# A change to a kernel

A Trainium2 kernel in Tile. Each change is traced through the code before it is run; then its result is given, and at the end why.

## The inputs

From the reference program:

~~~python
D_MODEL = 1024
BATCH = 1
SEQ = 256
DEPTH = 2
MIX_WIDTH = D_MODEL
M_HEADS = 4
M_HEAD_DIM = (MIX_WIDTH // 2) // M_HEADS
M_WIDTH = M_HEADS * M_HEAD_DIM
A_HEADS = 8
A_HEAD_DIM = (MIX_WIDTH - M_WIDTH) // A_HEADS
A_WIDTH = A_HEADS * A_HEAD_DIM
D_FF = 4 * D_MODEL
CONV_WIDTH = 5
M_CHUNK = 64
DILATED_PATTERNS = ((128, 1), (512, 4), (2048, 16))
BAND_BLOCK = 64
ROPE_THETA = 10000.0
NORM_EPS = 1e-6
NEG_INF = -1e30
IN_SPLITS = (M_WIDTH, M_WIDTH, M_WIDTH, M_WIDTH, 2 * M_HEADS, 2 * M_HEADS, A_WIDTH, A_WIDTH, A_WIDTH)
IN_WIDTH = 4 * M_WIDTH + 4 * M_HEADS + 3 * A_WIDTH
MIX_WIDTH_2 = D_MODEL
GM_HEADS = 4
GM_WIDTH = MIX_WIDTH_2 // 2
GM_HEAD_DIM = GM_WIDTH // GM_HEADS
GM_CHUNK = 128
GLA_HEADS = 4
GLA_WIDTH = MIX_WIDTH_2 - GM_WIDTH
GLA_DV = GLA_WIDTH // GLA_HEADS
GLA_KEY_WIDTH = GLA_WIDTH // 2
GLA_DK = GLA_KEY_WIDTH // GLA_HEADS
GLA_GATE_RANK = 16
GLA_TAU = 16.0
GLA_CHUNK = 64
D_FF_2 = 2816
N_EXPERTS = 8
TOP_K = 2
D_FF_EXPERT = 3584
def setup_inputs(seed=0):
    out = dict(first_inputs(seed))
    for name, value in second_inputs(seed + 1).items():
        if name != "x":
            out[name + "_2"] = value
    return out
def setup_inputs(seed=0):
    import zlib
    import numpy as np
    out = dict(_drawn_inputs(seed))
    spreads = {}
    factors = {'gate_i_b': 8.0,
     'head_norm_g': 3.349,
     'gm_ln_g_2': 2.943,
     'gm_ln_b_2': 8.0,
     'gla_ba_2': 3.503}
    for name, (base, spread) in spreads.items():
        noise = np.random.default_rng([zlib.crc32(name.encode()), seed]).standard_normal(out[name].shape)
        drawn = base * np.exp(spread * noise) if base else spread * noise
        out[name] = __import__('jax').numpy.asarray(drawn.astype(out[name].dtype))
    for name, factor in factors.items():
        out[name] = (out[name] * factor).astype(out[name].dtype)
    return out
~~~

## The kernel

This version passes the check below. Parts that the changes do not touch are left out, as marked.

~~~python
from contextlib import ExitStack, contextmanager, nullcontext
import numpy as np
import concourse.bacc as bacc
import concourse.bass as bass
import concourse.tile as tile
from concourse import mybir
from concourse.bass_utils import run_bass_kernel_spmd
F32 = mybir.dt.float32
F32R = mybir.dt.float32r
BF16 = mybir.dt.bfloat16
I32 = mybir.dt.int32
AF = mybir.ActivationFunctionType
OP = mybir.AluOpType
AX = mybir.AxisListType
P = 128
D = 1024
SEQ = 256
BIG = float(2.0 ** 99)
class Env:
    pass
def shape_constants():
    c = {}
# ... lines 23 to 43 left out
    same = (i[:, None] // 64) == (i[None, :] // 64)
# ... lines 45 to 62 left out
RANKS = (-1, 0, 6, 1, 5, 2, 4, 3)
WIN = (1024, 0, 512, 2064, 2576, 3088, 1536)
DENSE = (512, 256, 512, 512, 512, 512)
DENSE_AT = tuple(sum(DENSE[:f]) for f in range(len(DENSE)))
def units(w, rows, cols):
    out = []
    for r, m in rows:
        for c, n in cols:
            b = w[..., r:r + m, c:c + n]
            b = b.reshape(*w.shape[:-2], m // P, P, n)
            out.append(np.moveaxis(b, -3, -2).reshape(*w.shape[:-2], P, m // P * n))
    return np.ascontiguousarray(np.stack(out, axis=-3))
def every(n, step=512):
    return [(i, step) for i in range(0, n, step)]
# ... lines 77 to 124 left out
def setup(nc, tc, I, stack):
    E = Env()
    E.nc, E.tc, E.I = nc, tc, I
    pool = lambda name, bufs=1, **k: stack.enter_context(tc.tile_pool(name=name, bufs=bufs, **k))
    E.cp = pool("cp")
    E.wp = pool("wp")
    E.xp = pool("xp")
    E.ps = pool("ps", 4, space=bass.MemoryType.PSUM)
    E.X = [E.xp.tile([P, D], F32, name=f"X{b}", tag=f"X{b}") for b in range(2)]
    E.xx = E.xp.tile([P, 8, 2, 2, P], F32R, name="xx")
    E.xh, E.xl = (E.xx[:, :, i].rearrange("p k b t -> p b k t") for i in range(2))
    E.yh = E.xp.tile([P, 8, SEQ], F32R, name="yh")
    E.yl = E.xp.tile([P, 8, SEQ], F32R, name="yl")
    E.ident = E.cp.tile([P, P], F32, name="ident")
    nc.scalar.dma_start(E.ident, I["c_ident"])
    E.nhalf = E.cp.tile([P, 8], F32, name="nhalf")
    nc.gpsimd.memset(E.nhalf, -0.5)
    early = E.cp.tile([P, 8], F32, name="early")
    nc.scalar.activation(early, E.nhalf, AF.Square)
    E.uid = E.nraw = 0
    E.st = {}
    E.extra, E.pieces, E.fetched, E.ready = None, 4, [], []
    return E
def mm_tile(E, tag="mm", shape=(P, 512)):
    E.uid += 1
    return E.ps.tile(list(shape), F32, tag=tag, name=f"{tag}{E.uid}")
def raw_tile(E):
    E.uid += 1
    E.nraw += 1
    pool, tag, bufs = (E.extra, "rawx", 3) if E.extra is not None and E.nraw % 7 >= 4 else (E.wp, "raw", 4)
    return pool.tile([P, 4, 512], F32, tag=tag, bufs=bufs, name=f"raw{E.uid}")
def fetch_unit(E, src, k, n):
    raw = raw_tile(E).rearrange("p a b -> p (a b)")[:, 0:k * n]
    E.nc.sync.dma_start(raw, src)
    return raw
def parts_of(E, r, k, n):
    E.uid += 1
    hi = E.wp.tile([P, 4 * 512], F32R, tag="hi", bufs=4, name=f"hi{E.uid}")
    lo = E.wp.tile([P, 4 * 512], F32R, tag="lo", bufs=4, name=f"lo{E.uid}")
    step = max(1, k // E.pieces) * n
    for c in range(0, k * n, step):
        E.last = split_parts(E, r[:, c:c + step], hi[:, c:c + step], lo[:, c:c + step])
    return tuple(x[:, 0:k * n].rearrange("p (k n) -> p k n", k=k) for x in (hi, lo))
def load_unit(E, src, k, n):
    if E.ready:
        return E.ready.pop(0)
    return parts_of(E, E.fetched.pop(0) if E.fetched else fetch_unit(E, src, k, n), k, n)
def in_order(E, yes=True):
    return E.tc.manual_schedule(engines={E.nc.vector.engine, E.nc.scalar.engine}) if yes else nullcontext()
@contextmanager
def behind(E, ins):
    with ExitStack() as s:
        for i in ins:
            s.enter_context(E.tc.issue_after(i.ins))
        yield
def mm3(E, out, ah, al, wh, wl, start, stop):
    nc = E.nc
    nc.tensor.matmul(out, lhsT=ah, rhs=wh, start=start, stop=False)
    nc.tensor.matmul(out, lhsT=ah, rhs=wl, start=False, stop=False)
    nc.tensor.matmul(out, lhsT=al, rhs=wh, start=False, stop=stop)
def project(E, cols, ah, al, tag="acc", nblk=2):
    for _ in project_steps(E, cols, ah, al, tag, nblk):
        pass
def project_steps(E, cols, ah, al, tag="acc", nblk=2, fine=False):
    units = [[load_unit(E, w[u], 4, n) for u in range(2)] for w, n, _ in cols]
    for b in range(nblk):
        outs = []
        for (_, n, evac), un in zip(cols, units):
# ... lines 193 to 201 left out
        if b == 0 and nblk == 2 and not fine:
            yield
            for (_, _, evac), out in zip(cols, outs):
                evac(0, out)
def project_T(E, w, n, evac, tag="acc"):
    nc = E.nc
    units = [load_unit(E, w[u], 4, n) for u in range(2)]
    for j in range(n // P):
        out = mm_tile(E, tag)
        f = slice(P * j, P * j + P)
        for k in range(8):
            wh, wl = (a[:, k % 4, f] for a in units[k // 4])
            nc.tensor.matmul(out, lhsT=wh, rhs=E.xx[:, k].rearrange("p a b t -> p (a b t)"), start=k == 0, stop=False)
            nc.tensor.matmul(out[:, 0:256], lhsT=wl, rhs=E.xh[:, :, k, :], start=False, stop=k == 7)
        evac(j, out[:, 0:256], out[:, 256:512])
def both(E, out, a, b):
    return E.nc.vector.tensor_tensor(out, a, b, op=OP.add)
def split_T(E, src, nchunk, hi, lo, scale=None):
    nc = E.nc
    pt = mm_tile(E)
# ... lines 222 to 226 left out
        nc.vector.tensor_tensor(lo, v, hi.bitcast(F32), op=OP.subtract)
# ... lines 228 to 234 left out
def rsqrt(E, pool, v, n, name):
    E.uid += 1
    r = pool.tile([P, n], F32, tag=name, bufs=2, name=f"{name}{E.uid}")
    E.root = E.nc.gpsimd.tensor_tensor(r, v, E.nhalf[:, 0:n], op=OP.pow)
    return r
def rms_scale(E, pool, x, name):
    nc = E.nc
    E.uid += 1
    sq = pool.tile([P, D], BF16, tag="sq", bufs=1, name=f"sq{E.uid}")
    ss = pool.tile([P, 1], F32, tag="ss", bufs=4, name=f"ss{E.uid}")
    nc.scalar.activation(sq, x, AF.Square, scale=1.0 / 32.0, accum_out=ss)
    v = pool.tile([P, 1], F32, tag="sv", bufs=4, name=f"sv{E.uid}")
    nc.vector.tensor_scalar(v, ss, 1e-6, None, OP.add)
    return rsqrt(E, pool, v, 1, name)
def first_setup(E, pool):
    nc, I = E.nc, E.I
    F = Env()
    F.p = pool
    t = lambda name, shape, dt=F32: pool.tile(list(shape), dt, name=name, tag=name)
# ... lines 254 to 274 left out
def first_constants(E, F):
    nc, I, pool = E.nc, E.I, F.p
    gsel = pool.tile([P, 8], F32, tag="gsel0", name="gsel0")
    mm = pool.tile([P, 512], F32, tag="tmp", bufs=5, name="mm0")
    for dst, src in ((F.rope, "rope"), (F.nbias, "nbias"), (gsel, "gsel"), (mm, "mmask")):
        nc.sync.dma_start(dst, I["c_" + src])
    with behind(E, [E.root]):
        for dst, src in ((F.gsel, gsel), (F.mmask, mm), (F.identr, E.ident)):
            nc.gpsimd.tensor_copy(dst, src)
def rev(a, n):
    return bass.AP(tensor=a.tensor, offset=a.offset + n - 1, ap=[a.ap[0], [-1, n]])
def first_norm(E, F, l, b, r=None):
# ... lines 287 to 291 left out
    for h in range(2):
        E.uid += 1
        u = p.tile([P, 512], F32, tag="tmp", bufs=5, name=f"nx{E.uid}")
# ... lines 295 to 298 left out
def first_layer(E, F, l, then, begin):
    nc, I, p = E.nc, E.I, F.p
    X = E.X
    def t(tag, shape, dt=F32, bufs=1):
        E.uid += 1
        return p.tile(list(shape), dt, tag=tag, bufs=bufs, name=f"{tag}_{E.uid}")
# ... lines 305 to 311 left out
    def ev_v(b, ps):
        nc.scalar.activation(F.va[b][:, :, 0:P], ps.rearrange("p (h d) -> p h d", h=4), AF.Copy)
    yield from project_steps(E, [(w_in(1024), 512, ev_v)], E.xh, E.xl)
    def conv_part(i):
        def evac(j, a, b):
            m = mT[i][:, j, 2:258]
            nc.scalar.activation(m, a, AF.Copy)
            both(E, m, m, b)
        return evac
# ... lines 321 to 339 left out
    def ev_gates(j, a, b):
        nc.scalar.activation(gs, a, AF.Identity, bias=gb)
        both(E, gs, gs, b)
# ... lines 343 to 374 left out
    def ev_rope(i):
        def evac(b, ps):
# ... lines 377 to 380 left out
            uv, wv = u.rearrange("p (h d) -> p h d", d=64), w.rearrange("p (h d) -> p h d", d=64)
            bc = lambda o, n: F.rope[:, b, o:o + n].unsqueeze(1).to_broadcast([P, 8, n])
            nc.vector.tensor_tensor(uv, sv, bc(0, 64), op=OP.mult)
            nc.gpsimd.tensor_tensor(wv[:, :, 0:32], sv[:, :, 32:64], bc(64, 32), op=OP.mult)
# ... lines 385 to 391 left out
    def turn(i, b, u):
        pt = mm_tile(E)
        for c in range(4):
            nc.tensor.transpose(pt[:, c * P:(c + 1) * P], u[:, c * P:(c + 1) * P], E.ident)
        nc.scalar.activation(qkT[i][:, :, P * b:P * b + P], pt.rearrange("p (c t) -> p c t", t=P), AF.Copy)
    conv(0)
    project(E, [(w_in(2064), 512, ev_rope(0))], E.xh, E.xl)
    conv(1)
    av = [t(f"av{b}", [P, 512]) for b in range(2)]
    def ev_av(b, ps):
        nc.scalar.activation(av[b], ps, AF.Copy)
    project(E, [(w_in(2576), 512, ev_rope(1))], E.xh, E.xl)
    project(E, [(w_in(3088), 512, ev_av)], E.xh, E.xl)
# ... lines 405 to 408 left out
    def mlstm_weights(h):
        S = mm_tile(E, "acc")
# ... lines 411 to 414 left out
        for d in range(2):
            W = mm_tile(E)
# ... lines 417 to 421 left out
            e = t("w1", [P, 384], bufs=10)
            cut = 256 if d == 0 else P
            r = 32 * d + h
            nc.scalar.activation(e[:, 0:cut], W[:, 0:cut], AF.Exp, bias=cT[:, 0, r:r + 1])
# ... lines 426 to 429 left out
    def mlstm_out(h, pw):
        for b in range(2):
            N = mm_tile(E, "acc")
            nv = N[:, 0:258].rearrange("p (d f) -> p d f", d=2)
            for d in range(2):
                if d == 0:
                    parts = [(0, pw[0][:, P:256])] if b == 0 else [(0, pw[0][:, 0:P]), (1, pw[0][:, 256:384])]
                else:
                    parts = [(0, pw[1][:, 0:P]), (1, pw[1][:, 256:384])] if b == 0 else [(1, pw[1][:, P:256])]
                for j, (k, a) in enumerate(parts):
                    nc.tensor.matmul(nv[:, d, :], lhsT=a, rhs=F.va[k][:, h, :], start=j == 0, stop=j == len(parts) - 1)
            dn = t("dn", [P, 2], bufs=2)
# ... lines 442 to 448 left out
            junk = t("junk", [P, P], BF16, bufs=2)
            nc.scalar.activation(junk, hh, AF.Square, scale=2.0 / np.sqrt(128.0), accum_out=hs[b][:, h:h + 1])
    att = {}
    def attend(b, h):
        if h == 0:
            att[b] = (mm_tile(E, "acc"), t("al", [P, 8], bufs=2))
        r = 64 * (h % 2)
        ps = mm_tile(E)
        nc.tensor.matmul(ps[:, 0:256], lhsT=qkT[0][r:r + 64, h // 2, P * b:P * b + P], rhs=qkT[1][r:r + 64, h // 2, :],
                         start=True, stop=True)
        e, nm = t("w1", [P, 384], bufs=10)[:, 0:256], t("anm", [P, 1], bufs=4)
        nc.vector.tensor_tensor_reduce(e, ps[:, 0:256], F.nbias[:, b, :], 1.0, BIG, OP.add, OP.min, nm)
        nc.scalar.activation(e, e, AF.Exp, bias=nm, scale=-1.0, accum_out=att[b][1][:, h:h + 1])
        return b, h, ps, e
    def attend_out(b, h, ps, e):
        o = att[b][0]
        for k in range(2):
            nc.tensor.transpose(ps[:, 256 + P * k:256 + P * k + P], e[:, P * k:P * k + P], E.ident)
        eT = t("w1", [P, 384], bufs=10)[:, 0:256]
        nc.scalar.activation(eT, ps[:, 256:512], AF.Copy)
        for k in range(2):
            nc.tensor.matmul(o[:, 64 * h:64 * h + 64], lhsT=eT[:, P * k:P * k + P], rhs=av[k][:, 64 * h:64 * h + 64],
                             start=k == 0, stop=k == 1)
        if h == 7:
            attend_end(b)
    def attend_end(b):
        o, lt = att[b]
        rl = t("arl", [P, 8], bufs=2)
        nc.vector.reciprocal(rl, lt)
        oa = t("tmp", [P, 512], bufs=5)
        nc.vector.tensor_tensor(oa.rearrange("p (h d) -> p h d", d=64), o.rearrange("p (h d) -> p h d", d=64),
                                rl.unsqueeze(2).to_broadcast([P, 8, 64]), op=OP.mult)
        split_T(E, oa, 4, E.yh[:, 4:8, P * b:P * b + P], E.yl[:, 4:8, P * b:P * b + P])
    hg = t("tmp", [P, 512], bufs=5)
    nc.gpsimd.dma_start(hg, I["head_norm_g"][l].partition_broadcast(P))
    ogate = {}
    def ev_o(b, ps):
        mg = t("tmp", [P, 512], bufs=5)
        nc.scalar.activation(mg, ps, AF.Tanh, scale=0.5)
        nc.vector.scalar_tensor_tensor(mg, mg, 1.0, hg, op0=OP.add, op1=OP.mult)
        ogate[b] = mg
# ... lines 490 to 503 left out
    for b in range(2):
        nc.vector.tensor_scalar(hs[b], hs[b], 4e-6, None, OP.add)
        r = rsqrt(E, p, hs[b], 4, "hr")
        for h in range(4):
            s = slice(P * h, P * h + P)
            nc.vector.scalar_tensor_tensor(hm[b][:, s], hm[b][:, s], r[:, h:h + 1], ogate[b][:, s], op0=OP.mult, op1=OP.mult)
        split_T(E, hm[b], 4, E.yh[:, 0:4, P * b:P * b + P], E.yl[:, 0:4, P * b:P * b + P])
    rs2 = []
    def ev_out(b, f, ps):
        s = X[b][:, 512 * f:512 * f + 512]
        nc.vector.tensor_tensor(s, ps, s, op=OP.add)
        if b == 1 and f == 1:
            next(steps)
        split_T(E, s, 4, E.xh[:, b, 4 * f:4 * f + 4, :], E.xl[:, b, 4 * f:4 * f + 4, :], scale=g2[:, 4 * f:4 * f + 4])
        if f == 1:
            r = rms_scale(E, p, X[b], "rs")
            q = t("rq", [P, 1], bufs=2)
            nc.vector.tensor_tensor(q, r, r, op=OP.mult)
            rs2.append(q)
    def up(f, hh, hl):
        def square(ps):
            u = t("tmp", [P, 512], bufs=5)
            nc.scalar.activation(u, ps, AF.Relu)
            nc.vector.tensor_tensor(u, u, u, op=OP.mult)
            return u
        def evac(b, ps):
            split_T(E, square(ps), 4, hh[:, :, P * b:P * b + P], hl[:, :, P * b:P * b + P])
        def evac_T(j, a, b):
            u = t("tmp", [P, 512], bufs=5)[:, 0:256]
            nc.scalar.activation(u, a, AF.Copy)
            both(E, u, u, b)
            nc.vector.scalar_tensor_tensor(u, u, 0.0, u, op0=OP.max, op1=OP.mult)
            split_parts(E, u, hh[:, j, :], hl[:, j, :])
        if f == 0:
            yield from project_steps(E, [(I["w_up"][l, 0:2], 512, evac)], E.xh, E.xl, tag="mm")
        else:
            project_T(E, I["w_up"][l, 2 * f:2 * f + 2], 512, evac_T, tag="mm")
    def ev_down(b, o, ps):
        s = X[b][:, 512 * o:512 * o + 512]
        nc.vector.scalar_tensor_tensor(s, ps, rs2[b], s, op0=OP.mult, op1=OP.add)
        if o == 1:
            if b == 1:
                next(begin())
            then(b)
    steps = ffn(E, up, [512] * 8, lambda f, o: I["w_down"][l, 2 * f + o], ev_down)
    out_project(E, I["w_out"][l], (1, 0), ev_out)
    run(steps)
def run(steps):
    for _ in steps:
        pass
def out_project(E, w, order, evac, loaded=None):
    acc = [[mm_tile(E, "acc") for _ in range(2)] for _ in range(2)]
    units = [[load_unit(E, w[2 * u + f], 4, 512) for f in range(2)] for u in order]
    if loaded is not None:
        loaded()
    for b in range(2):
        s = slice(P * b, P * b + P)
        for i, u in enumerate(order):
            for f in range(2):
                wh, wl = units[i][f]
                for c in range(4):
                    k = 4 * u + c
                    mm3(E, acc[b][f], E.yh[:, k, s], E.yl[:, k, s], wh[:, c, :], wl[:, c, :],
                        i == 0 and c == 0, i == 1 and c == 3)
        for f in range(2):
            evac(b, f, acc[b][f])
def ffn(E, up, widths, w_down, evac, nblk=2):
    ng = len(widths)
    parts = [(E.yh[:, 4 * i:4 * i + 4, 0:P * nblk], E.yl[:, 4 * i:4 * i + 4, 0:P * nblk]) for i in range(2)]
    yield from up(0, *parts[0])
    acc = None
    for f in range(ng):
        if f + 1 < ng:
            run(up(f + 1, *parts[(f + 1) % 2]))
        if acc is None:
            acc = [[mm_tile(E, "acc") for _ in range(2)] for _ in range(nblk)]
        if f == ng - 2:
            continue
        last = f == ng - 1
        todo = [f - 1, f] if last else [f]
        units = {}
        for g in todo:
# ... lines 586 to 588 left out
        if not last:
            order.sort(key=lambda v: v[2])
        for b, g, o in order:
            (wh, wl), (hh, hl) = units[g][o], parts[g % 2]
            nch, s = widths[g] // P, slice(P * b, P * b + P)
            for c in range(nch):
                mm3(E, acc[b][o], hh[:, c, s], hl[:, c, s], wh[:, c, :], wl[:, c, :],
                    g == 0 and c == 0, g == ng - 1 and c == nch - 1)
            if g == ng - 1:
                evac(b, o, acc[b][o])
def first_end(E, F, b):
    nc, p = E.nc, F.p
    if b == 0:
        F.fg = p.tile([P, D], F32, name="fg", tag="qT")
        nc.gpsimd.dma_start(F.fg, E.I["final_g"][0].partition_broadcast(P))
    r = rms_scale(E, p, E.X[b], "rs")
    nc.vector.scalar_tensor_tensor(E.X[b], E.X[b], r, F.fg, op0=OP.mult, op1=OP.mult)
    split_X(E, b)
ALPHA = float(4.0 ** 0.25)
NEXP = 8
FE = 3584
def second_setup(E, pool):
    nc, I = E.nc, E.I
    G = Env()
    G.p = pool
    def tmp():
        E.uid += 1
        return pool.tile([P, 512], F32, tag="tmp", bufs=4, name=f"tmp{E.uid}")
    G.tmp = tmp
    G.tri = pool.tile([P, 6, P], F32, name="tri")
    G.csel = pool.tile([P, 2], F32, name="csel")
# ... lines 620 to 622 left out
def router_setup(E, G):
    nc, I, pool = E.nc, E.I, G.p
    t = lambda name, shape: pool.tile(list(shape), F32, name=name)
    G.slot, G.before, col = t("slot", [P, P]), t("before", [P, 8, 8]), t("scol", [P, 2, 8])
    G.lg, G.sel = ([t(f"{n}{b}", [P, 8]) for b in range(2)] for n in ("lg", "sel"))
    G.rw, G.rsum, part = t("rw", [P, 2, 8, 8]), t("rsum", [P, 16]), t("rpart", [P, 2, 8])
    G.lp, G.xT = {}, {}
    nc.gpsimd.dma_start(G.slot, I["c_slot"])
# ... lines 631 to 633 left out
    for a in (1, 0):
        nc.gpsimd.tensor_tensor(G.rw[:, a], G.rw[:, 0], col[:, a, :].unsqueeze(2).to_broadcast([P, 8, 8]), op=OP.mult)
    nc.vector.tensor_reduce(part, G.rw.rearrange("p a c e -> p a e c"), axis=AX.X, op=OP.add)
    ps = mm_tile(E)
    nc.tensor.matmul(ps[:, 0:16], lhsT=G.tri[:, 5, :], rhs=part.rearrange("p a e -> p (a e)"), start=True, stop=True)
    nc.vector.tensor_scalar(G.rsum[:, 0:8], ps[:, 0:8], -1.0, None, OP.mult)
    nc.vector.tensor_copy(G.rsum[:, 8:16], ps[:, 8:16])
def halves(x):
    return [x[:, 512 * h:512 * h + 512] for h in range(2)]
def half_stats(E, p, h, b):
    if h == 0:
        E.uid += 1
        E.st[b] = p.tile([P, 2, 6], F32, tag="bst", bufs=2, name=f"bst{E.uid}")
    E.nc.vector.bn_stats(E.st[b][:, h, :], halves(E.X[b])[h])
def deep_norm(E, p, b, f, g, bias, summed=None, stats=None):
    for h, s in enumerate(halves(E.X[b])):
        E.nc.vector.scalar_tensor_tensor(s, s, ALPHA, f[h], op0=OP.mult, op1=OP.add)
        if summed is not None:
            summed(b, h)
        half_stats(E, p, h, b)
    mean, r = norm_halves(E, p, b, g, bias)
    if stats is not None:
        stats(b, mean, r)
def norm_halves(E, p, b, g, bias, done=None):
    nc = E.nc
    E.uid += 1
    mv = p.tile([P, 2], F32, tag="bmv", bufs=2, name=f"bmv{E.uid}")
    v = p.tile([P, 1], F32, tag="bv", bufs=2, name=f"bv{E.uid}")
# ... lines 662 to 664 left out
    g, bias, half = halves(g), halves(bias), halves(E.X[b])
    for h, s in enumerate(half):
        nc.vector.scalar_tensor_tensor(s, s, mv[:, 0:1], g[h], op0=OP.subtract, op1=OP.mult)
    for h, s in enumerate(half):
        nc.vector.scalar_tensor_tensor(s, s, r, bias[h], op0=OP.mult, op1=OP.add)
        if done is not None:
            done(b, h)
    return mv[:, 0:1], r
def split_X(E, b):
    for h in range(2):
        split_T(E, E.X[b][:, 512 * h:512 * h + 512], 4, E.xh[:, b, 4 * h:4 * h + 4, :], E.xl[:, b, 4 * h:4 * h + 4, :])
def mixer(E, l, place, then, begin=None, out_loaded=None, **norm):
    nc, I = E.nc, E.I
    X = E.X
    def t(tag, shape, dt=F32, bufs=1):
        E.uid += 1
        return p.tile(list(shape), dt, tag=tag, bufs=bufs, name=f"{tag}_{E.uid}")
    w_in = lambda c: I["w_in_2"][l, c // 256:c // 256 + 2]
    first = project_steps(E, [(w_in(512), 512, lambda b, ps: ev_gv(b, ps)), (w_in(1536), 512, lambda b, ps: ev_v(b, ps))],
                          E.xh, E.xl)
    next(first)
    yield
    G, p = place()
# ... lines 688 to 697 left out
    for c in range(1, 4):
        nc.gpsimd.memset(qz[c], 0.0)
    sg = t("sg", [P, 4, SEQ])
    gm = {}
    def ev_gv(b, ps):
        w = G.tmp()
        nc.scalar.activation(w, ps, AF.Gelu)
        bst, mv, v = t("gst", [P, 4, 6], bufs=2), t("gmv", [P, 4, 2], bufs=2), t("gvv", [P, 4], bufs=2)
# ... lines 706 to 710 left out
        for h in range(4):
            s = slice(P * h, P * h + P)
            nc.vector.tensor_scalar(w[:, s], w[:, s], mv[:, h, 0:1], r[:, h:h + 1], OP.subtract, OP.mult)
        nc.vector.tensor_tensor(w, w, lg, op=OP.mult)
        nc.vector.tensor_tensor(w, w, lb, op=OP.add)
        gm[b] = w
    gv = [t(f"gv{b}", [P, 512]) for b in range(2)]
    def ev_v(b, ps):
        nc.scalar.activation(gv[b], ps, AF.Copy)
    run(first)
    aT = t("aT", [17, SEQ])
    nc.vector.memset(aT, 1.0)
    def ev_alr(j, a, b):
        nc.scalar.activation(aT[0:16, :], a[0:16], AF.Copy)
        both(E, aT[0:16, :], aT[0:16, :], b[0:16])
    project_T(E, I["w_alr"][l], P, ev_alr)
    gg = [t(f"gg{b}", [P, 512]) for b in range(2)]
    def ev_g(b, ps):
        w = G.tmp()
        nc.scalar.activation(w, ps, AF.Tanh, scale=0.5)
        nc.vector.scalar_tensor_tensor(gg[b], w, 1.0, ps, op0=OP.add, op1=OP.mult)
        nc.gpsimd.tensor_tensor(gg[b], gg[b], ng, op=OP.mult)
# ... lines 733 to 735 left out
    for b in range(2):
        nc.tensor.matmul(z[:, 256 * b:256 * b + 256], lhsT=aT[:, P * b:P * b + P], rhs=wa2, start=True, stop=True)
    la = G.tmp()
    nc.scalar.activation(la, z, AF.Abs)
    nc.scalar.activation(la, la, AF.Exp, scale=-1.0)
    nc.scalar.activation(la, la, AF.Ln, bias=1.0)
    nc.vector.scalar_tensor_tensor(la, z, 0.0, la, op0=OP.min, op1=OP.subtract)
    run(steps)
    for b in range(2):
# ... lines 745 to 758 left out
    ep, en, es, dc = t("ep", [P, 2, 256]), t("en", [P, 2, 256]), t("es", [P, 2, 256]), t("dc", [P, 2, 4])
    flat = lambda a: a.rearrange("p b f -> p (b f)")
    nc.scalar.activation(flat(ep), cum, AF.Exp)
    nc.scalar.activation(flat(en), cum, AF.Exp, scale=-1.0)
    nc.scalar.activation(flat(es), rest, AF.Exp)
    nc.scalar.activation(dc, dcp[:, 0:8].rearrange("p (q c) -> p q c", q=2), AF.Exp)
# ... lines 765 to 768 left out
    def ev_qk(b, ps):
# ... lines 770 to 774 left out
        for c in range(2):
            nc.tensor.transpose(pt[:, c * P:c * P + P], q[:, c * P:c * P + P], E.ident)
            nc.tensor.transpose(pt[:, 256 + c * P:256 + c * P + P], k[:, c * P:c * P + P], E.ident)
        nc.scalar.activation(qT[b], pt[:, 0:256].rearrange("p (c t) -> p c t", c=2), AF.Copy)
        nc.scalar.activation(kT[b], pt[:, 256:512].rearrange("p (c t) -> p c t", c=2), AF.Copy)
        for j in range(2):
            if 2 * b + j:
# ... lines 782 to 791 left out
    for c in range(3):
# ... lines 793 to 797 left out
        for q in range(2):
            for j in range(2):
                s = slice(64 * j, 64 * j + 64)
                own = kv[s, 256 * q + P * j:256 * q + P * j + P]
                if c == 0:
                    nc.vector.tensor_copy(st[1][s, q, :], own)
                else:
                    nc.vector.scalar_tensor_tensor(st[c + 1][s, q, :], st[c][s, q, :], dc[s, q, c:c + 1], own,
                                                   op0=OP.mult, op1=OP.add)
    def ev_gu(j, a, b):
        u = G.tmp()[:, 0:256]
        nc.scalar.activation(u, a, AF.Copy)
        both(E, u, u, b)
        nc.scalar.activation(u, u, AF.Gelu)
        nc.vector.tensor_tensor(u, u, sg[:, j, :], op=OP.mult)
        split_parts(E, u, E.yh[:, j, :], E.yl[:, j, :])
    project_T(E, w_in(0), 512, ev_gu)
    for b in range(2):
        ow = [mm_tile(E) for _ in range(2)]
        o = []
        for h in range(4):
# ... lines 819 to 826 left out
            o.append(ov)
        ss, ob = t("oss", [P, 4], bufs=2), G.tmp()
        for h in range(4):
            junk = t("junk", [P, P], BF16)
            nc.scalar.activation(junk, o[h], AF.Square, scale=2.0 / np.sqrt(128.0), accum_out=ss[:, h:h + 1])
        nc.vector.tensor_scalar(ss, ss, 4e-6, None, OP.add)
        r = rsqrt(E, p, ss, 4, "or")
        for h in range(4):
            s = slice(P * h, P * h + P)
            nc.vector.scalar_tensor_tensor(ob[:, s], o[h], r[:, h:h + 1], gg[b][:, s], op0=OP.mult, op1=OP.mult)
        split_T(E, ob, 4, E.yh[:, 4:8, P * b:P * b + P], E.yl[:, 4:8, P * b:P * b + P])
    parts = [{}, {}]
    def ev_out(b, f, ps):
        parts[b][f] = ps
        if f == 1:
            if b == 1 and begin is not None:
                next(begin())
            with in_order(E, b == 1 and begin is None):
                deep_norm(E, G.p, b, [parts[b][0], parts[b][1]], mg, mb, **norm)
                then(b)
    out_project(E, I["w_out_2"][l], (0, 1), ev_out, out_loaded)
def split_parts(E, v, hi, lo):
    a = E.nc.scalar.activation(hi, v, AF.Copy)
    return a, E.nc.vector.tensor_tensor(lo, v, hi.bitcast(F32), op=OP.subtract)
def norm_rows(E, p, l, c, tag="row8", bufs=1):
    E.uid += 1
    row = p.tile([P, 2048], F32, tag=tag, bufs=bufs, name=f"rows{E.uid}")
    E.nc.gpsimd.dma_start(row, E.I["srow"][l, c:c + 2048].partition_broadcast(P))
    return row[:, 0:1024], row[:, 1024:2048]
def swiglu_up(E, p, wg, wu, n, ah, al, nblk, hh, hl):
    nc = E.nc
    sg = {}
    def ev_gate(b, ps):
        E.uid += 1
        sg[b] = p.tile([P, 512], F32, tag="tmp", bufs=4, name=f"sg{E.uid}")
        nc.scalar.activation(sg[b][:, 0:n], ps, AF.Silu)
    def ev_up(b, ps):
        u = sg[b]
        nc.vector.tensor_tensor(u[:, 0:n], u[:, 0:n], ps, op=OP.mult)
        s = slice(P * b, P * b + P)
        split_T(E, u, n // P, hh[:, 0:n // P, s], hl[:, 0:n // P, s])
    yield from project_steps(E, [(wg, n, ev_gate), (wu, n, ev_up)], ah, al, tag="mm", nblk=nblk)
def swiglu_up_T(E, p, wg, wu, n, hh, hl):
    nc = E.nc
    sg = {}
    def tmp():
        E.uid += 1
        return p.tile([P, 512], F32, tag="tmp", bufs=4, name=f"wide{E.uid}")
    def ev_gate(j, a, b):
        if j % 2 == 0:
            sg[j // 2] = tmp().rearrange("p (c t) -> p c t", c=2)
        u = sg[j // 2][:, j % 2, :]
        nc.scalar.activation(u, a, AF.Copy)
        both(E, u, u, b)
        nc.scalar.activation(u, u, AF.Silu)
    def ev_up(j, a, b):
        if j % 2 == 0:
            sg["u"] = tmp().rearrange("p (c t) -> p c t", c=2)
        u, g = sg["u"][:, j % 2, :], sg[j // 2][:, j % 2, :]
        nc.scalar.activation(u, a, AF.Copy)
        both(E, u, u, b)
        nc.vector.tensor_tensor(u, g, u, op=OP.mult)
        split_parts(E, u, hh[:, j, :], hl[:, j, :])
    project_T(E, wg, n, ev_gate, tag="mm")
    project_T(E, wu, n, ev_up, tag="mm")
def dense_ffn(E, G, l, i, then, begin):
    I, p = E.I, G.p
    g, b_ = norm_rows(E, p, l, 3584)
    widths = list(DENSE)
    def at(k, f):
        u = 2 * widths[:f].count(widths[f])
        return I[k if widths[f] == 512 else k + "_s"][i, u:u + 2]
    def up(f, hh, hl):
        w = (at("ffn_w_gate_2", f), at("ffn_w_up_2", f), widths[f])
        if f == 0:
            yield from swiglu_up(E, p, *w, E.xh, E.xl, 2, hh, hl)
        else:
            swiglu_up_T(E, p, *w, hh, hl)
    parts = [{}, {}]
    def ev(b, o, ps):
        parts[b][o] = ps
        if o == 1:
            if b == 1:
                next(begin())
            deep_norm(E, p, b, [parts[b][0], parts[b][1]], g, b_)
            then(b)
    yield from ffn(E, up, widths, lambda f, o: at("ffn_w_down_2", f)[o], ev)
def route_half(E, G, b, h):
    nc = E.nc
    xT = G.tmp().rearrange("p (c t) -> p c t", t=P)
    pt = mm_tile(E)
    for c in range(4):
        nc.tensor.transpose(pt[:, c * P:(c + 1) * P], E.X[b][:, 512 * h + c * P:512 * h + (c + 1) * P], E.ident)
    nc.scalar.activation(xT, pt.rearrange("p (c t) -> p c t", t=P), AF.Copy)
    G.xT[h] = xT
    if h == 1:
        G.lp[b] = mm_tile(E)
        for k in range(8):
            nc.tensor.matmul(G.lp[b][:, 0:8], lhsT=G.xT[k // 4][:, k % 4, :], rhs=G.rw[:, 0, k, :], start=k == 0, stop=k == 7)
def route(E, G, b, mean, r):
    nc = E.nc
    def t(tag, shape, bufs=1):
        E.uid += 1
        return G.p.tile(list(shape), F32, tag=tag, bufs=bufs, name=f"{tag}_{E.uid}")
# ... lines 931 to 937 left out
    nc.vector.tensor_tensor(eq, eq, G.before, op=OP.mult)
# ... lines 939 to 941 left out
def moe_start(E, G, p, i):
    t = lambda n, shape, dt=F32: p.tile(list(shape), dt, tag=n, name=n)
    for n in ("th", "tl"):
        setattr(G, n, [t(f"{n}{b}", [P, D], F32R) for b in range(2)])
    G.by_expert, G.by_place = t("by_expert", [P, 8, 8]), t("by_place", [P, 8, 8])
    G.gate, G.pos = G.by_expert[:, 4:6], G.by_expert[:, 0:2]
    G.mx, G.ex = t("mx", [P, 2]), t("ex", [P, 2, 8])
    G.pick0 = t("pick0", [P, 2, P], F32R)
    E.extra, E.nraw = p, 3
    w = (E.I["exp_w_gate_2"][i, 0], E.I["exp_w_up_2"][i, 0])
    E.fetched = [fetch_unit(E, a[u], 4, 512) for a in w for u in range(2)]
    few = t("few_c", [P, P + 16])
    E.nc.gpsimd.dma_start(few, E.I["c_few"])
    G.off, G.fold = few[:, 0:P], t("fold", [P, P], F32R)
    G.ranks, G.index = few[:, P:P + 8], few[:, P + 8:P + 16]
    E.nc.gpsimd.memset(G.fold[:, 0:64].bitcast(F32), 0.0)
    E.nc.gpsimd.tensor_copy(G.fold[:, 64:P], E.ident[:, 0:64])
def pick(E, G, out, b, e):
    return E.nc.vector.tensor_scalar(out, G.slot, G.pos[:, b, e:e + 1], G.sel[b][:, e:e + 1], OP.is_equal, OP.mult)
def first_gather(E, G, b, picked):
    nc = E.nc
    for x, hi, lo in zip(halves(E.X[b]), halves(G.th[b]), halves(G.tl[b])):
        split_parts(E, x, hi, lo)
    pp = mm_tile(E)
    for a in range(b + 1):
        nc.tensor.matmul(pp[:, 0:8], lhsT=G.tri[:, 4 if a == b else 5, :], rhs=G.sel[a], start=a == 0, stop=a == b)
    nc.vector.tensor_copy(G.pos[:, b, :], pp[:, 0:8])
    pick(E, G, G.pick0[:, b, :], b, 0)
    if b == 1:
        for a in range(2):
# ... lines 972 to 974 left out
    if b == 0:
        zero = E.xh[:, 1, 0:4, :]
        nc.gpsimd.memset(zero.bitcast(F32), 0.0)
        G.xp = [mm_tile(E, "acc") for _ in range(2)]
        for xp in G.xp:
            nc.tensor.matmul(xp, lhsT=zero[:, 0, :], rhs=zero, start=True, stop=False)
    for h, xp in enumerate(G.xp):
        for c in range(4):
            k = 4 * h + c
            for x in (G.th[b], G.tl[b]):
                nc.tensor.matmul(xp[:, P * c:P * c + P], lhsT=x[:, P * k:P * k + P], rhs=G.pick0[:, b, :],
                                 start=False, stop=b == 1 and c == 3 and x is G.tl[1])
        if b == 1:
            d = slice(4 * h, 4 * h + 4)
# ... lines 989 to 992 left out
def moe(E, G, p, l, i, out):
    nc, tc, I = E.nc, E.tc, E.I
    X = E.X
    def t(tag, shape, dt=F32, bufs=1):
        E.uid += 1
        return p.tile(list(shape), dt, tag=tag, bufs=bufs, name=f"{tag}_{E.uid}")
    slot, lg, sel, th, tl = G.slot, G.lg, G.sel, G.th, G.tl
    gate, pos, place = G.gate, G.pos, G.by_place
    room = G.p.tile([P, 16, P], F32R, tag="row8", name="room")
    picked = room[:, 0:8].rearrange("p (a b) s -> p a b s", b=2)
    def counts():
# ... lines 1004 to 1008 left out
        nc.vector.tensor_copy(num, cp[:, 0:8])
        gt, eq = (G.tmp()[:, 0:64].rearrange("p (a b) -> p a b", b=8) for _ in range(2))
        prod = G.tmp().rearrange("p (r a b) -> p r a b", a=8, b=8)
        other, this = num.unsqueeze(1).to_broadcast([P, 8, 8]), num.unsqueeze(2).to_broadcast([P, 8, 8])
        nc.vector.tensor_tensor(gt, other, this, op=OP.is_gt)
        nc.vector.tensor_tensor(eq, other, this, op=OP.is_equal)
        nc.vector.tensor_tensor(eq, eq, G.before, op=OP.mult)
# ... lines 1016 to 1023 left out
        nc.vector.tensor_copy(own[:, 7, :], G.index)
        by = lambda r0, r1: (prod[:, 0:r1 - r0], gt.unsqueeze(1).to_broadcast([P, r1 - r0, 8, 8]),
                             own[:, r0:r1, :].unsqueeze(2).to_broadcast([P, r1 - r0, 8, 8]))
        def placed(r0, r1):
            o, a, v = by(r0, r1)
            nc.vector.tensor_tensor(o, a, v, op=OP.mult)
            nc.vector.tensor_reduce(place[:, r0:r1, :], o, axis=AX.X, op=OP.add)
# ... lines 1031 to 1042 left out
        placed(4, 6)
        values = lambda a, engines, top: nc.values_load_multi_w_load_instructions(a, engines=engines, min_val=0, max_val=top)[1]
        return (nc.values_load(most_i[0:1, 0:1], min_val=0, max_val=SEQ), values(ints[0:1, 0, :], {nc.tensor.engine}, 1),
                values(ints[0:1, 1, :], {nc.sync.engine}, NEXP - 1))
    picks = {0: (G.pick0, picked[:, 2])}
    small = index = None
    def places(e):
        s = t("places", [P, P])
        nc.vector.scalar_tensor_tensor(s, G.off, place[:, 6, e:e + 1], slot, op0=OP.mult, op1=OP.add)
        return s
    def pick_all(e, out):
        at = places(e)
        for b in range(2):
            nc.vector.tensor_scalar(out[:, b, :], at, place[:, b, e:e + 1], place[:, 2 + b, e:e + 1], OP.is_equal, OP.mult)
    def pick_next(e):
        picks[e] = picked[:, e % 2], picked[:, 2 + e % 2]
        pick_all(e, picks[e][0])
    def gather(e, h):
        d = slice(4 * h, 4 * h + 4)
        for part, out in ((th, E.xh), (tl, E.xl)):
            xp = mm_tile(E)
            for c in range(4):
                k = 4 * h + c
                for b in range(2):
                    nc.tensor.matmul(xp[:, P * c:P * c + P], lhsT=part[b][:, P * k:P * k + P], rhs=picks[e][0][:, b, :],
                                     start=b == 0, stop=b == 1)
            nc.scalar.activation(out[:, e % 2, d, :], xp.rearrange("p (c s) -> p c s", c=4), AF.Copy)
    both_x = [E.yl[:, :, P:SEQ], room[:, 8:16]]
    def beside(e):
        for i, x in enumerate((E.xl, E.xh)):
            nc.scalar.activation(both_x[e % 2][:, :, 64 * i:64 * i + 64], x[:, e % 2, :, 0:64], AF.Copy)
    def turn(e):
        own, turned = picks[e]
        if e == 0:
            pick_all(e, own)
        pt = mm_tile(E)
        for b in range(2):
            nc.tensor.transpose(pt[:, P * b:P * b + P], own[:, b, :].bitcast(F32), E.ident)
        for b in range(2):
            nc.tensor.matmul(pt[:, 256:257], lhsT=own[:, b, :].bitcast(F32), rhs=place[:, 4 + b, e:e + 1],
                             start=b == 0, stop=b == 1)
        nc.scalar.activation(turned, pt[:, 0:256].rearrange("p (b s) -> p b s", b=2), AF.Copy)
        nc.scalar.activation(weight[:, e % 2:e % 2 + 1], pt[:, 256:257], AF.Copy)
    weight = t("weight", [P, 2])
    hidden = [(E.yh[:, 4 * j:4 * j + 4, 0:P], E.yl[:, 4 * j:4 * j + 4, 0:P], E.yh[:, 4 * j:4 * j + 4, 64:64 + P])
              for j in range(2)]
    tokens = [(E.xh[:, j], E.xl[:, j], both_x[j]) for j in range(2)]
    ys = {}
    y_first = [t(f"y{o}", [P, 512]) for o in range(2)]
    nf = FE // 512
    turns = []
    for e in range(0, NEXP, 2):
        turns += [(e, 0)] + [(e + j, f + 1 - j) for f in range(nf - 1) for j in range(2)] + [(e + 1, nf - 1)]
    last = nf * NEXP - 1
    def product(out, a, k0, unit, start, stop, few_too, more=None):
        def all_of(small):
            for c in range(4):
                k, wh, wl = k0 + c, unit[0][:, c, :], unit[1][:, c, :]
                f, l = start and c == 0, stop and c == 3
                if small:
                    nc.tensor.matmul(out, lhsT=a[2][:, k, :], rhs=wh, start=f, stop=False)
                    nc.tensor.matmul(out, lhsT=a[2][:, k, :], rhs=wl, start=False, stop=l)
                else:
                    mm3(E, out, a[0][:, k, :], a[1][:, k, :], wh, wl, f, l)
        if few_too is None:
            return all_of(False)
        with tc.If(few_too > 0) as cmp:
            all_of(True)
            if more is not None:
                more()
        with cmp.Else():
            all_of(False)
    raws, w = {}, {}
    def fetch(e, f, k, u):
        src = I[("exp_w_gate_2", "exp_w_up_2", "exp_w_down_2")[k]][i]
        src = src[0, 2 * f + u] if e == 0 else src[bass.ds(index[e], 1), 2 * f + u].rearrange("o p f -> p (o f)")
        return fetch_unit(E, src, 4, 512)
    def high(n, k, u):
        e, f = turns[n]
        raws[n, k, u] = E.fetched.pop(0) if E.fetched else fetch(e, f, k, u)
        E.uid += 1
        w[n, k, u] = [E.wp.tile([P, 4, 512], F32R, tag=x, bufs=4, name=f"{x}{E.uid}") for x in ("hi", "lo")]
        nc.scalar.activation(w[n, k, u][0].rearrange("p k n -> p (k n)"), raws[n, k, u], AF.Copy)
    def low(n, k, u):
        hi, lo = (x.rearrange("p k n -> p (k n)") for x in w[n, k, u])
        return nc.vector.tensor_tensor(lo, raws.pop((n, k, u)), hi.bitcast(F32), op=OP.subtract)
    FIRST = 2
    state = {}
    def up(n, k):
        e = turns[n][0]
        known = small[e] if n >= FIRST else None
        state[n, k] = ps = mm_tile(E)
        for u in range(2):
            product(ps, tokens[e % 2], 4 * u, w.pop((n, k, u)), u == 0, u == 1, known)
    def low_rows(n, k):
        if n < FIRST:
            return
        state[n, k, "low"] = r = G.tmp().bitcast(F32R)
        nc.scalar.activation(r, state[n, k], AF.Copy)
    def folds(n):
        for k in range(2):
            nc.tensor.matmul(state[n, k], lhsT=G.fold, rhs=state.pop((n, k, "low")), start=False, stop=True, skip_group_check=True)
    def activate(n):
        pg, pu = state.pop((n, 0)), state.pop((n, 1))
        u = G.tmp()
        nc.scalar.activation(u, pg, AF.Silu)
        nc.vector.tensor_tensor(u, u, pu, op=OP.mult)
        state[n] = u
    def turn_hidden(n):
        hh, hl, _ = hidden[n % 2]
        split_T(E, state.pop(n), 4, hh, hl)
    def beside_hidden(n):
        _, hl, both = hidden[n % 2]
        if n >= FIRST:
            nc.scalar.activation(both[:, :, 64:P], hl[:, :, 64:P], AF.Copy)
    def combine(e, o):
        s = slice(512 * o, 512 * o + 512)
        for b in range(2):
            c = mm_tile(E)
            for a in (e - 1, e):
                nc.tensor.matmul(c, lhsT=picks[a][1][:, b, :].bitcast(F32), rhs=ys[a, o], start=a < e, stop=a == e)
            nc.vector.tensor_tensor(X[b][:, s], c, X[b][:, s], op=OP.add)
    def finish(o):
        combine(NEXP - 1, o)
        for b in range(2):
            half_stats(E, G.p, o, b)
    accs = {}
    ahead, between = {}, {}
    at = {g: n for n, g in enumerate(turns)}
    for e in range(NEXP):
        todo = lambda n, f, *a, of=ahead: of.setdefault(n, []).append((f, a))
        if e:
            n = at[e - 2, nf - 1] - 1 if e > 1 else 0
            todo(n, pick_next, e)
            n += e > 1
            todo(n, gather, e, 0)
            todo(n, gather, e, 1, of=between)
            todo(n, beside, e, of=between)
        todo(at[e, 1], turn, e)
        if e % 2 and e + 1 < NEXP:
            n = at[e, nf - 1] + 1
            todo(n, combine, e, 0)
            todo(n, combine, e, 1, of=between)
    def some(n):
        e, f = turns[n]
        nxt, nxt2 = n + 1 <= last, n + 2 <= last
        known = small[e] if n >= FIRST else None
        fold = nxt and n + 1 >= FIRST
        both = fold and n >= FIRST and turns[n + 1][0] == e
        def down(o):
            product(acc[o], hidden[n % 2], 0, w.pop((n, 2, o)), f == 0, f == nf - 1, known,
                    (lambda: folds(n + 1)) if both and o == 1 else None)
        def down_end(o):
            if f == nf - 1:
                ys[e, o] = y_first[o] if e % 2 == 0 else G.tmp()
                nc.scalar.activation(ys[e, o], acc[o], AF.Copy, scale=weight[:, e % 2:e % 2 + 1])
        if f == 0:
            accs[e] = [mm_tile(E, "acc") for _ in range(2)]
        acc = accs[e]
        if nxt:
            high(n + 1, 1, 1)
            low(n + 1, 1, 1)
            up(n + 1, 0)
        high(n, 2, 0)
        if nxt:
            low_rows(n + 1, 0)
        turn_hidden(n)
        high(n, 2, 1)
        low(n, 2, 0)
        beside_hidden(n)
        if nxt:
            up(n + 1, 1)
        low(n, 2, 1)
        if nxt2:
            high(n + 2, 0, 0)
        if nxt:
            low_rows(n + 1, 1)
        for g, a in ahead.get(n, ()):
            g(*a)
        if nxt2:
            low(n + 2, 0, 0)
            high(n + 2, 0, 1)
        down(0)
        down_end(0)
        for g, a in between.get(n, ()):
            g(*a)
        if nxt2:
            low(n + 2, 0, 1)
            high(n + 2, 1, 0)
        down(1)
        if fold and not both:
            with tc.If(small[turns[n + 1][0]] > 0):
                folds(n + 1)
        if nxt2:
            low(n + 2, 1, 0)
        if nxt:
            activate(n + 1)
        if n == last:
            finish(0)
        down_end(1)
    with behind(E, G.last):
        for k in range(2):
            for u in range(2):
                if E.ready:
                    w[0, k, u] = E.ready.pop(0)
                else:
                    high(0, k, u)
                    after = low(0, k, u)
    for k in range(2):
        up(0, k)
    E.fetched = [fetch(*turns[n], k, u) for n, k, u in
                 ((1, 0, 0), (1, 0, 1), (1, 1, 0), (1, 1, 1), (0, 2, 0), (0, 2, 1))]
# ... lines 1255 to 1268 left out
    E.extra = None
    with tc.If(count > P):
        moe_rest(E, G, p, i, pos, sel, gate, th, tl, picked)
    for b in range(2):
        norm_halves(E, G.p, b, g, b_, lambda b, h: nc.sync.dma_start(
            out[P * b:P * b + P, 512 * h:512 * h + 512], halves(X[b])[h]))
def moe_rest(E, G, p, i, pos, sel, gate, th, tl, picked):
    nc, tc, I, X = E.nc, E.tc, E.I, E.X
    def t(tag, shape, bufs=1, dt=F32):
        E.uid += 1
        return p.tile(list(shape), dt, tag=tag, bufs=bufs, name=f"r{tag}_{E.uid}")
    cur = t("cur", [P, 6, 8])
    nc.vector.tensor_scalar(cur[:, 0:2, :], pos, float(P), None, OP.subtract)
    for b in range(2):
        nc.vector.tensor_copy(cur[:, 2 + b, :], sel[b])
    nc.vector.tensor_copy(cur[:, 4:6, :], gate)
    def unit(w, e, j):
        raw = raw_tile(E)
        nc.sync.dma_start(raw.rearrange("p a b -> p (a b)"), w[bass.ds(e, 1), j].rearrange("o p f -> p (o f)"))
        return raw
    with tc.For_i(0, NEXP, 1) as e:
        pick, pickT = picked[:, 0], picked[:, 1]
        pt = mm_tile(E)
        for b in range(2):
            nc.vector.tensor_scalar(pick[:, b, :], G.slot, cur[:, b, 0:1], cur[:, 2 + b, 0:1], OP.is_equal, OP.mult)
            nc.tensor.transpose(pt[:, P * b:P * b + P], pick[:, b, :].bitcast(F32), E.ident)
        nc.vector.tensor_copy(pickT, pt[:, 0:256].rearrange("p (b s) -> p b s", b=2))
        xg = raw_tile(E)[:, 0:2, :].rearrange("p a (c s) -> p (a c) s", s=P)
        for h in range(2):
            xp = mm_tile(E)
            for c in range(4):
                k = 4 * h + c
                for j, x in enumerate((th[0], tl[0], th[1], tl[1])):
                    nc.tensor.matmul(xp[:, P * c:P * c + P], lhsT=x[:, P * k:P * k + P], rhs=pick[:, j // 2, :],
                                     start=j == 0, stop=j == 3)
            nc.vector.tensor_copy(xg[:, 4 * h:4 * h + 4, :], xp.rearrange("p (c s) -> p c s", c=4))
        y = [mm_tile(E, "acc") for _ in range(2)]
        for f in range(7):
            ps = []
            for w in ("exp_w_gate_2", "exp_w_up_2"):
                o = mm_tile(E)
                for u in range(2):
                    raw = unit(I[w][i], e, 2 * f + u)
                    for c in range(4):
                        nc.tensor.matmul(o, lhsT=xg[:, 4 * u + c, :], rhs=raw[:, c, :],
                                         start=u == 0 and c == 0, stop=u == 1 and c == 3)
                ps.append(o)
            hid, hT = G.tmp(), G.tmp().rearrange("p (c t) -> p c t", t=P)
            nc.scalar.activation(hid, ps[0], AF.Silu)
            nc.vector.tensor_tensor(hid, hid, ps[1], op=OP.mult)
# ... lines 1319 to 1322 left out
            for o in range(2):
                raw = unit(I["exp_w_down_2"][i], e, 2 * f + o)
                for c in range(4):
                    nc.tensor.matmul(y[o], lhsT=hT[:, c, :], rhs=raw[:, c, :],
                                     start=f == 0 and c == 0, stop=f == 6 and c == 3)
        ys = G.tmp()
        for o in range(2):
            s = slice(512 * o, 512 * o + 512)
            nc.vector.tensor_copy(ys, y[o])
            for b in range(2):
                c = mm_tile(E)
                nc.tensor.matmul(c, lhsT=pickT[:, b, :].bitcast(F32), rhs=ys, start=True, stop=True)
                nc.vector.scalar_tensor_tensor(X[b][:, s], c, cur[:, 4 + b, 0:1], X[b][:, s],
                                               op0=OP.mult, op1=OP.add)
# ... lines 1337 to 1339 left out
    for b in range(2):
        for h, x in enumerate(halves(X[b])):
            nc.vector.bn_stats(E.st[b][:, h, :], x)
def body(nc, tc, I, out):
    with ExitStack() as stack:
        E = setup(nc, tc, I, stack)
# ... lines 1346 to 1348 left out
        with tc.tile_pool(name="first", bufs=1) as p:
            F = first_setup(E, p)
            mixers = [mixer(E, 0, lambda: (G, p), lambda b: split_X(E, b), lambda: dense), None]
            layers = [first_layer(E, F, 0, lambda b: first_norm(E, F, 1, b), lambda: layers[1]),
                      first_layer(E, F, 1, lambda b: first_end(E, F, b), lambda: mixers[0])]
            scaled, last = first_norm(E, F, 0, 0)
            unit = lambda: E.ready.append(parts_of(E, E.fetched.pop(0), 4, 512))
            with behind(E, scaled):
                unit()
# ... lines 1358 to 1364 left out
        with ExitStack() as rest:
            G = second_setup(E, rest.enter_context(tc.tile_pool(name="second", bufs=1)))
            own = rest.enter_context(ExitStack())
            p = own.enter_context(tc.tile_pool(name="mixers", bufs=1))
            def experts_pool():
                own.close()
                G.q = rest.enter_context(tc.tile_pool(name="experts", bufs=1))
                moe_start(E, G, G.q, 0)
            def split_next():
                E.ready.append(parts_of(E, E.fetched.pop(0), 4, 512))
            def half(b, h):
                if b == 1 and h == 0:
                    split_next()
                route_half(E, G, b, h)
            mixers[1] = mixer(E, 1, lambda: (G, p), lambda b: first_gather(E, G, b, split_next), out_loaded=experts_pool,
                              summed=half, stats=lambda b, mean, r: route(E, G, b, mean, r))
            dense = dense_ffn(E, G, 0, 0, lambda b: split_X(E, b), lambda: mixers[1])
            run(mixers[0])
            router_setup(E, G)
# ... lines 1384 to 1386 left out
def kernel(**inputs):
    ins = lay_out(inputs)
    nc = bacc.Bacc("TRN2", target_bir_lowering=False, num_devices=1)
    I = {k: nc.dram_tensor(f"in_{k}_dram", v.shape, mybir.dt.from_np(v.dtype), kind="ExternalInput").ap()
         for k, v in ins.items()}
    out = nc.dram_tensor("out_0_dram", (SEQ, D), F32, kind="ExternalOutput").ap()
    with tile.TileContext(nc) as tc:
        body(nc, tc, I, out)
    if not nc.is_finalized():
        nc.finalize()
    r = run_bass_kernel_spmd(nc, [{f"in_{k}_dram": v for k, v in ins.items()}], core_ids=[0])
    return r.results[0]["out_0_dram"].reshape(1, SEQ, D)
~~~

## The check

Each version is built for the chip and then run in the instruction-level simulator with its race detector on. The run must end, and the outputs must be finite and agree with the reference within bounds. A version can fail by a data race, a semaphore race, a deadlock, NaN or inf, wrong values, a read of memory that it has not written, or a refusal by the build. The simulator fills memory that was never written with NaN and refuses most reads of bytes that still belong to an earlier tile. Tile gives a tile its slot at its first write; tiles of one tag take their slots in the order in which the code first writes them, while other ready work may be reordered; a deadlock over slots is found when the kernel is built.

## Change 1, to the kernel above

~~~diff
--- before.py
+++ after.py
@@ -1088,7 +1088,8 @@
               for j in range(2)]
     tokens = [(E.xh[:, j], E.xl[:, j], both_x[j]) for j in range(2)]
     ys = {}
-    y_first = [t(f"y{o}", [P, 512]) for o in range(2)]
+    part = lambda n: t(n, [P, 512], F32R).rearrange("p (c f) -> p c f", c=8)
+    y_first = [[part("y0"), E.yh[:, :, 64 + P:SEQ]], [part("y1"), part("y1_lo")]]
     nf = FE // 512
     turns = []
     for e in range(0, NEXP, 2):
@@ -1160,7 +1161,9 @@
         for b in range(2):
             c = mm_tile(E)
             for a in (e - 1, e):
-                nc.tensor.matmul(c, lhsT=picks[a][1][:, b, :].bitcast(F32), rhs=ys[a, o], start=a < e, stop=a == e)
+                for j, part in enumerate(ys[a, o]):
+                    pick = picks[a][1][:, b, :] if a < e else picks[a][1][:, b, :].bitcast(F32)
+                    nc.tensor.matmul(c, lhsT=pick, rhs=part, start=a < e and j == 0, stop=a == e)
             nc.vector.tensor_tensor(X[b][:, s], c, X[b][:, s], op=OP.add)
     def finish(o):
         combine(NEXP - 1, o)
@@ -1194,8 +1197,14 @@
                     (lambda: folds(n + 1)) if both and o == 1 else None)
         def down_end(o):
             if f == nf - 1:
-                ys[e, o] = y_first[o] if e % 2 == 0 else G.tmp()
-                nc.scalar.activation(ys[e, o], acc[o], AF.Copy, scale=weight[:, e % 2:e % 2 + 1])
+                g, y = weight[:, e % 2:e % 2 + 1], acc[o].rearrange("p (c f) -> p c f", c=8)
+                if e % 2:
+                    ys[e, o] = [G.tmp()]
+                    nc.scalar.activation(ys[e, o][0], acc[o], AF.Copy, scale=g)
+                else:
+                    ys[e, o] = hi, lo = y_first[o]
+                    nc.scalar.activation(hi, y, AF.Copy, scale=g)
+                    nc.vector.scalar_tensor_tensor(lo, y, g, hi.bitcast(F32), op0=OP.mult, op1=OP.subtract)
         if f == 0:
             accs[e] = [mm_tile(E, "acc") for _ in range(2)]
         acc = accs[e]
~~~

### Trace

1. The diff, hunk by hunk. Hunk 1 replaces `y_first`, two F32 `[P, 512]` tiles, by two pairs of F32R `[P, 8, 64]` views. They are y0 with `E.yh[:, :, 64 + P:SEQ]`, and y1 with a new tile y1_lo. It adds one tag to the experts pool and a use of yh columns 192 to 255. Hunk 2 lets `combine` loop over the parts of `ys[a, o]`: for a < e the pick stays F32R, for a == e it is bitcast to F32. Hunk 3 makes `down_end` write hi on ScalarE and lo on VectorE for even e, and wraps the odd result in a one-element list. No explicit semaphore changes.

2. Names. `part` becomes a lambda in `moe`. `gather` and `combine` bind their own local `part` as a loop variable, so neither reads or alters the lambda. `pick` in `combine` is local too, and that function does not call the module's `pick`. `ys[e, o] = hi, lo = y_first[o]` stores the two-element list and unpacks it. `combine` then iterates over a list in both cases, two entries or one.

3. Shapes. `t("y0", [P, 512], F32R)` rearranged with c=8 gives [128, 8, 64]. `E.yh` is [P, 8, 256], so `[:, :, 192:256]` is [128, 8, 64] with a row step of 256 elements. `acc[o].rearrange("p (c f) -> p c f", c=8)` is [128, 8, 64]. In `combine`, c is [128, 512] and rhs is [128, 8, 64]. Does the builder take a 3-D moving operand beside a 2-D output? `nc.tensor.matmul(xp, lhsT=zero[:, 0, :], rhs=zero, ...)` does that in `first_gather` with zero [P, 4, 128], strided. Column order is the same: flat index 64c + f on both sides. Both write one 2 KiB bank.

4. Are yh columns 192:256 really free while y lives there? The users inside `moe` are `hidden`: `E.yh[:, 4*j:4*j+4, 0:P]` for hh, columns 0 to 127, and `E.yh[..., 64:64 + P]`, columns 64 to 191. `turn_hidden` writes 0:128. `beside_hidden` writes `both[:, :, 64:P]`, that is yh columns 128 to 191. `product` reads `a[2][:, k, :]`, 64 to 191, or `a[0]`, 0 to 127. `both_x` uses `E.yl[:, :, P:SEQ]`, which is yl. Nothing printed reaches 192 to 255. Earlier readers, `out_project` of the mixer through `E.yh[:, k, s]` with b=1, read 128:256, but the write of lo at expert 0's end is on the same live tile, so Tile orders it behind those reads. The printed part of `moe_rest` does not use yh.

5. Experts by hand. turns starts (0,0), (0,1), (1,0), (0,2), (1,1), ... and expert 0's f=6 sits at n=12, expert 1's at n=13. At n=12, `down(0)` finishes acc[0], then `down_end(0)`: ScalarE writes y0 = round(g·acc), VectorE writes lo = g·acc − hi into yh. `down_end(1)` does y1 and y1_lo. At n=13, e=1 is odd, so `ys[1, o] = [G.tmp()]`. At n=14, ahead runs `combine(1, 0)`, between runs `combine(1, 1)`, both after the writes in program order. Expert 2 next writes y_first at n=26, expert 4 at n=40, expert 6 at n=54; `combine` of the previous pair stands at 28 only for the pair (2,3), and n=14 is long before 26. The last pair: expert 6 at 54, expert 7 at 55, where `finish(0)` follows `down_end(0)`. So every read of `ys` has its write first, and each rewrite finds its old readers already traced.

6. Accumulation flags. For e=1: a=0, j=0 gives start=True; a=0, j=1 gives start=False, stop=False; a=1, j=0 gives start=False, stop=True. The first clears the bank's bits over all four quadrants, and the second and third add where bits are set, as the Trainium skill's PSUM page has it. All three write the same 512 columns and 128 partitions.

7. Operand kinds. `picks[a][1]` is `picked[:, 2 + a % 2]`, a view of room in F32R, so `[:, b, :]` unbitcast pairs F32R with F32R; the third pairs F32 with F32. The group mixes the two kinds; its sums are FP32 in PSUM whatever the input, and the Trainium skill names no condition tying the input dtypes of a group. hi is written as F32R by `activation`, lo as F32R by VectorE, the same producers as in `split_parts`. The turned pick holds 0 or 1, exact after rounding.

8. The new VectorE instruction: in0 is PSUM acc, the scalar `g` is SBUF weight [P, 1], in1 is `hi.bitcast(F32)` in SBUF. Only one tensor input lies in PSUM, which meets the limit on that page. Output is SBUF, all start at partition 0. Its value is y·g − hi, so hi + lo carries g·acc to beyond one rounded part. The signs agree: in0 op0 scalar, then subtract in1.

9. ScalarE and VectorE both read acc[o]'s bank. The VectorE read depends on hi, so it comes after the ScalarE write completes through Tile's wait. acc slots: 4 of tag acc, two experts live with two each; expert 2's pair at n=14 needs expert 0's pair released, now after VectorE's read at n=12. That read depends on nothing from n=14, so no cycle arises. The next expert overwriting `weight[:, 0:1]` in `turn(2)` has an additional reader to wait for, and that reader was traced before.

10. Space. y1_lo adds 2048 bytes. Printed tiles live with the experts pool: wp 98304, xp 40960, cp 576, sum 139840. Pool second: tri 3072, csel 8, tmp 8192, row8 8192, the router tiles 1600, statistics about 128: about 21190. Experts: th and tl 16384, by tiles 512, mx and ex 72, pick0 1024, rawx 24576, few 576, fold 512, places 512, weight 8, y tiles now 6144, cur 192: 50512. Total about 211540 against about 208 KiB, leaving about 1300. Padding to 32 bytes takes about 300. Left-out lines in `counts` and `route` add tiles of unknown size; in `counts`, num is of 8 columns and eq is borrowed from tmp. The total cannot be completed, but nothing printed passes the limit. This stays the open risk.

11. Weighing. The riskiest new access is lo in yh columns 192 to 255; `E.yh[:, 4 * j:4 * j + 4, 64:64 + P]` closes it, ending at 191. Order, flags, dtypes and values hold. A refusal for space is the one remaining possibility, not shown by a printed line. The forecast is that the version will pass.

Verdict before the run: it passes the check (chance of passing: 79 in 100).

### Result

The version passed the check. It also gave the right result on a Trainium2 chip.

## Why change 1 passed

A near version deadlocked:

~~~text
DeadlockException: Deadlock detected!
Tile tmp1558_12831 (needed by I-12832, InstActivation from kernel.py::1142) is waiting for a slot of tag 'tmp' of pool 'second' (bufs=4); all of that tag's slots are held by tmp1542_12711, tmp1543_12712, tmp1549_12771, tmp1550_12772.
Tile mm1567_12904 (needed by I-12905, InstMatmult from kernel.py::1165) is waiting for a slot of tag 'mm' of pool 'ps' (bufs=4); all of that tag's slots are held by mm1555_12783, mm1559_12833, mm1562_12847, mm1566_12898.
[cut]
~~~

From that version to this one:

~~~diff
--- before.py
+++ after.py
@@ -1162,7 +1162,7 @@
             c = mm_tile(E)
             for a in (e - 1, e):
-                for part in ys[a, o]:
-                    nc.tensor.matmul(c, lhsT=picks[a][1][:, b, :], rhs=part, start=part is ys[e - 1, o][0],
-                                     stop=part is ys[e, o][1])
+                for j, part in enumerate(ys[a, o]):
+                    pick = picks[a][1][:, b, :] if a < e else picks[a][1][:, b, :].bitcast(F32)
+                    nc.tensor.matmul(c, lhsT=pick, rhs=part, start=a < e and j == 0, stop=a == e)
             nc.vector.tensor_tensor(X[b][:, s], c, X[b][:, s], op=OP.add)
     def finish(o):
@@ -1198,9 +1198,12 @@
         def down_end(o):
             if f == nf - 1:
-                ys[e, o] = hi, lo = y_first[o] if e % 2 == 0 else [
-                    G.tmp().bitcast(F32R).rearrange("p (c f) -> p c f", c=8) for _ in range(2)]
                 g, y = weight[:, e % 2:e % 2 + 1], acc[o].rearrange("p (c f) -> p c f", c=8)
-                nc.scalar.activation(hi, y, AF.Copy, scale=g)
-                nc.vector.scalar_tensor_tensor(lo, y, g, hi.bitcast(F32), op0=OP.mult, op1=OP.subtract)
+                if e % 2:
+                    ys[e, o] = [G.tmp()]
+                    nc.scalar.activation(ys[e, o][0], acc[o], AF.Copy, scale=g)
+                else:
+                    ys[e, o] = hi, lo = y_first[o]
+                    nc.scalar.activation(hi, y, AF.Copy, scale=g)
+                    nc.vector.scalar_tensor_tensor(lo, y, g, hi.bitcast(F32), op0=OP.mult, op1=OP.subtract)
         if f == 0:
             accs[e] = [mm_tile(E, "acc") for _ in range(2)]
~~~

The place most likely to break was the `tmp` tag of pool `second`, with 4 slots. At n=13, `down_end(0)` and `down_end(1)` of expert 1 now take one `G.tmp()` each, through `ys[e, o] = [G.tmp()]`. These stay held until `combine(1, 0)` and `combine(1, 1)`, both placed in n=14. Before them n=14 calls `low_rows(15, 0)` and `low_rows(15, 1)`. With the tile of `activate(14)` that makes three held, the first `low_rows` takes the fourth, and `turn_hidden(14)` frees one for the second.

The near version took two per call, `for _ in range(2)`, so an odd expert's results fill all four. The message names the holders as two consecutive pairs, tmp1542 and tmp1543, then tmp1549 and tmp1550, which fits those two lists. By counting lines, the waiting activation is the one in `low_rows` and the waiting matmul the one in `combine`. The freeing `combine` is written later and itself lacks an `mm` slot; the link closing the cycle is cut, so that part is likely. The deciding rule: a request for a full tag waits until the last access to some holder has finished, and here the reader that would free the holders, the later `combine`, waits for a slot itself, as the message shows. Even experts use `y_first`, which takes no `tmp`.

The trace in hindsight. The forecast was right. Step 4's column count, step 6's flags and step 8's operands carried it, but no step counted `tmp` slots; step 9 counted only `acc`.

Step 5 is false in "sits at n=12": `turns` puts (0,6) at n=11. Its "before 26", "expert 4 at n=40" and "expert 6 at 54" should be 25, 39 and 53, and its "At n=12" should be n=11. Step 9's "VectorE's read at n=12" is likewise n=11. The order it argued still holds.

Step 10 left the space total open because of left-out lines; the build settles that. Step 7's mixed F32R and F32 group rested on the absence of a rule; the pass in simulator and on the chip settles it for this kernel.

To carry over. When a change alters how many tiles of a shared tag a result holds until a later call, count the slots held at each request of that tag written before the releasing call.
